# A change to a kernel

A Trainium2 kernel in raw Bass. Each change is traced through the code before it is run; then its result is given, and at the end why.

## The inputs

From the reference program:

~~~python
D_MODEL = 1024
BATCH = 1
SEQ = 512
DEPTH = 1
DEC_BATCH = 1
DEC_SEQ = 64
PAST_LEN = 128
CHUNK = 64
H_M = 4
HD_M = 128
D_M = H_M * HD_M
CONV_W = 4
H_FOX = 8
HD_FOX = 64
D_FOX = H_FOX * HD_FOX
FOX_BLOCK = 128
H_MEM = 4
HD_MEM = 128
D_MEM = H_MEM * HD_MEM
N_MEM = 256
N_BRANCH = 3
SPLIT_SIZES = (D_M, D_M, D_M, D_M, H_M, H_M, D_FOX, D_FOX, D_FOX, H_FOX, D_MEM, N_BRANCH * D_MODEL)
N_IN = 4 * D_M + 2 * H_M + 3 * D_FOX + H_FOX + D_MEM + N_BRANCH * D_MODEL
PEER_HEADS = 8
PEER_DQ = 256
N_KEYS = 128
N_EXPERTS = N_KEYS * N_KEYS
PEER_TOPK = 16
PEER_BLOCK = 256
EPS = 1e-6
kernel_name = 'hybrid_mlstm_fox_peer_stream'
~~~

The reference program's inputs, by name, type and shape:

~~~text
x_prompt: float32 [1, 512, 1024]
x_sample: float32 [1, 64, 1024]
mem_prompt: float32 [1, 256, 1024]
cache_fox_k: float32 [1, 1, 128, 8, 64]
cache_fox_v: float32 [1, 1, 128, 8, 64]
cache_fox_lf: float32 [1, 1, 128, 8]
state_mlstm_c: float32 [1, 1, 4, 128, 128]
state_mlstm_n: float32 [1, 1, 4, 128]
state_mlstm_m: float32 [1, 1, 4]
state_conv: float32 [1, 1, 3, 1024]
cache_mem_k: float32 [1, 1, 256, 4, 128]
cache_mem_v: float32 [1, 1, 256, 4, 128]
norm_mix: float32 [1, 1024]
w_in: float32 [1, 1024, 7184]
conv_w: float32 [1, 4, 1024]
conv_b: float32 [1, 1024]
b_m_i: float32 [1, 4]
b_m_f: float32 [1, 4]
norm_m_head: float32 [1, 512]
b_fox_f: float32 [1, 8]
norm_mem: float32 [1, 1024]
w_mem_kv: float32 [1, 1024, 1024]
w_up_m: float32 [1, 512, 1024]
w_up_f: float32 [1, 512, 1024]
w_up_c: float32 [1, 512, 1024]
w_out: float32 [1, 1024, 1024]
norm_ffn: float32 [1, 1024]
peer_wq: float32 [1, 1024, 2048]
peer_keys: float32 [1, 8, 2, 128, 128]
peer_u: float32 [1, 16384, 1024]
peer_v: float32 [1, 16384, 1024]
norm_final: float32 [1024]
~~~

## The kernel

This version passes the check below. Parts that the changes do not touch are left out, as marked.

~~~python
from contextlib import ExitStack
import concourse.bass as bass
from concourse import mybir
F32 = mybir.dt.float32
BF16 = mybir.dt.bfloat16
U32 = mybir.dt.uint32
ALU = mybir.AluOpType
ACT = mybir.ActivationFunctionType
AX = mybir.AxisListType
P = 128
D = 1024
KT = D // P
TP, TS = 512, 64
T = TP + TS
HALF = T // 2
NTT = 5
NMEM = 256
PAST = 128
HM, HF, HC = 4, 8, 4
FD = 64
NB = 3
EPS = 1e-6
NPH = 8
NKEY = 128
TOPK = 16
NHC = NPH * 2
NCH = 128
GRP = 4
NG = NCH // GRP
SQRT_HM = 128 ** -0.5
N_MEMK, N_MEMV, N_T, N_MV, N_FV, N_SMALL = 4, 4, 24, 4, 4, 1
U_MEMV = N_MEMK
U_T = U_MEMV + N_MEMV
U_MV = U_T + N_T
U_FV = U_MV + N_MV
U_SMALL = U_FV + N_FV
U_MERGE = U_SMALL + N_SMALL
N_JP = 4
N_PER_JP = NB + 2 * NB
U_OUT = U_MERGE + N_JP * N_PER_JP
U_WQ = U_OUT + KT
U_PEER = U_WQ + NHC
U_V = U_PEER + NCH
RAW, RING = 4, 8
MQ, MK, FQ, FK, CQ, MO = 0, 4, 8, 12, 16, 20
C_MIX, C_FFN, C_FIN, C_MEM, C_HEAD, C_CW, C_CB, C_ZB, C_IB = 0, 8, 16, 24, 32, 36, 68, 76, 77
N_PAR = 78
TBLK = 96
NBLK = T // TBLK
GT = 4
BODY = RING
J_G = 6
G_BODY = 2 * BODY
J_END = J_G + T // GT // G_BODY
N_TK = 21
N_MD, N_MA = 13, 13
def attention_items():
    items = [("fox", 2 * hp + hh, qi) for hp in range(HF // 2) for qi in range(NTT) for hh in range(2)]
    return items + [("mem", h, qi) for h in range(HC) for qi in range(NTT)]
def out_slot(kind, h):
    return h // 2 if kind == "fox" else 4 + h
def columns(kind, qi):
    if kind == "mem":
        return NMEM
    return (qi + 1) * P if qi < 4 else PAST + TS
def scale_of(kind):
    return FD ** -0.5 if kind == "fox" else 128 ** -0.5
def out_index(i):
    nf = HF * NTT
    return i // 2 if i < nf else nf // 2 + i - nf
def program(nc, a, o):
    ctx = ExitStack()
    with ctx:
        BASE = (nc.sbuf_base + 63) // 64 * 64
        used = [BASE]
        def place(name, offset, shape, dt):
            return nc.alloc_sbuf_tensor_at(name, shape, dt, offset=offset)
        def sb(name, shape, dt):
            size = 2 if dt == BF16 else 4
            n = size
            for x in shape[1:]:
                n *= x
            t = place(name, used[0], shape, dt)
            used[0] += (n + 31) // 32 * 32
            return t
        def sem(name):
            return ctx.enter_context(nc.semaphore(name))
        ps = ctx.enter_context(nc.psum_tensor("ps", [P, 8, 512], F32))
        xT = sb("xT", [P, KT, T], F32)
        act_hi = sb("act_hi", [P, KT, T], BF16)
        act_lo = sb("act_lo", [P, KT, T], BF16)
# ... lines 92 to 94 left out
        par = sb("par", [P, N_PAR], F32)
# ... lines 96 to 103 left out
        ARENA = used[0]
        proj = place("proj", ARENA, [P, 24, T], F32)
        proj_b = place("proj_b", ARENA, [P, 24, 2, T], BF16)
        mem_x = place("mem_x", ARENA, [P, KT, NMEM], F32)
        mem_sq = place("mem_sq", ARENA + 8192, [P, KT, NMEM], F32)
        mem_h = place("mem_h", ARENA + 16384, [P, KT, NMEM], F32)
        mix_sq = place("mix_sq", ARENA, [P, KT, T], F32)
        mix_h = place("mix_h", ARENA + 24576, [P, KT, T], F32)
# ... lines 112 to 118 left out
        mem_hi = place("mem_hi", V0, [P, KT, NMEM], BF16)
        mem_lo = place("mem_lo", V0 + 4096, [P, KT, NMEM], BF16)
# ... lines 121 to 127 left out
        wk = sb("wk", [P, 5, T], F32)
# ... lines 129 to 146 left out
        S = place("S", ARENA, [P, NTT, NHC, NKEY], F32)
# ... lines 148 to 165 left out
        gsb = place("gsb", ARENA, [P, 2, P, TBLK], F32)
# ... lines 167 to 175 left out
        used[0] = ARENA
        W_hi = sb("W_hi", [P, 2, GRP, T], BF16)
        W_lo = sb("W_lo", [P, 2, GRP, T], BF16)
        Gb = sb("Gb", [P, 2, GRP, T], F32)
        Hb = sb("Hb", [P, 2, GRP, T], F32)
        wb = sb("wb", [P, 2, T], F32)
        fin_sq = sb("fin_sq", [P, KT, T], F32)
        fin_y = sb("fin_y", [P, KT, T], F32)
        gd = nc.dram_tensor("gd", (NCH, P, T), F32, kind="Internal").ap()
        hd = nc.dram_tensor("hd", (NCH, P, T), F32, kind="Internal").ap()
        raw_loaded = [sem(f"raw_loaded{i}") for i in range(RAW)]
        hi_ready, lo_ready, unit_used = sem("hi_ready"), sem("lo_ready"), sem("unit_used")
# ... lines 188 to 190 left out
        n_sq, n_ssq, n_rms, n_inv = sem("n_sq"), sem("n_ssq"), sem("n_rms"), sem("n_inv")
        n_scaled, n_hi, n_lo = sem("n_scaled"), sem("n_hi"), sem("n_lo")
# ... lines 193 to 205 left out
        x2_ready = sem("x2_ready")
        q_evac, s_ready, s_evac = sem("q_evac"), sem("s_ready"), sem("s_evac")
        tk, tk_exp, tk_turned, soft, paired = sem("tk"), sem("tk_exp"), sem("tk_turned"), sem("soft"), sem("paired")
        b_col, b_hot, b_prod, b_evac, b_written = (
            sem("b_col"), sem("b_hot"), sem("b_prod"), sem("b_evac"), [sem("b_written0"), sem("b_written1")])
        h_written = [sem("h_written0"), sem("h_written1")]
        gh_in = [sem("gh_in0"), sem("gh_in1")]
        gelu_done, w_mul, w_hi_done, w_lo_done = sem("gelu_done"), sem("w_mul"), sem("w_hi_done"), sem("w_lo_done")
        v_ready, acc_done = sem("v_ready"), sem("acc_done")
        y_out = sem("y_out")
# ... lines 216 to 218 left out
        def _(sp):
            def load(src, slot, first, need):
                if not first:
                    sp.wait_ge(lo_ready, need)
                sp.dma_start(raw[:, slot, :], src).then_inc(raw_loaded[slot], 16)
            for n in range(RAW):
                load(a["units"][n], n, True, 0)
            with sp.Fori(1, U_PEER // RAW) as i:
                for k in range(RAW):
                    load(a["units"][i * RAW + k], k, False, i * RAW + k - RAW + 1)
            for n in range(U_PEER // RAW * RAW, U_PEER):
                load(a["units"][n], n % RAW, False, n - RAW + 1)
            with sp.Fori(0, NCH // RAW) as i:
                for k in range(RAW):
                    load(a["u_units"][i * RAW + k], (U_PEER + k) % RAW, False, i * RAW + (U_PEER + k - RAW + 1))
            for k in range(2 * GRP):
                load(a["v_units"][k], (U_V + k) % RAW, False, U_V + k - RAW + 1)
            def load_gh(g, pg, need):
                if need is not None:
                    sp.wait_ge(w_mul, need)
                for src, dst in ((gd, Gb), (hd, Hb)):
                    sp.dma_start(dst[:, pg, :, :], src[bass.ds(g * GRP, GRP)].rearrange("c e t -> e c t"))\
                        .then_inc(gh_in[pg], 16)
            def load_group(g, pg):
                load_gh(g, pg, (g - 1) * GRP)
                for k in range(GRP):
                    load(a["v_units"][g * GRP + k], (U_V + k) % RAW, False, g * GRP + (U_V + k - RAW + 1))
            for b in range(2):
                sp.wait_ge(b_written[b], 8 * NBLK)
                sp.wait_ge(h_written[b], 8 * (NCH - 2 * GRP))
            load_gh(0, 0, None)
            load_gh(1, 1, None)
            with sp.Fori(0, (NG - 4) // 2) as i:
                for b in range(2):
                    load_group(i * 2 + 2 + b, b)
            for b in range(2):
                sp.wait_ge(h_written[b], 8 * NCH)
            for g in range(NG - 2, NG):
                load_group(g, g % 2)
            sp.wait_ge(n_scaled, 4 * KT)
            sp.dma_start(o["y"], fin_y[:, :, :]).then_inc(y_out, 16)
            sp.wait_ge(y_out, 16)
        @block.gpsimd
        def _(pool):
            pool.memset(ones[:, :], 1.0).then_inc(consts, 1)
            pool.memset(ident[:, :], 0.0).then_inc(filled, 1)
            pool.memset(identb[:, :], 0.0).then_inc(filled, 1)
            pool.memset(causal[:, :], 1.0).then_inc(filled, 1)
            pool.memset(maskneg[:, :], 0.0).then_inc(filled, 1)
            pool.memset(epsb[:, :], EPS).then_inc(consts, 1)
            pool.memset(oneb[:, :], 1.0).then_inc(consts, 1)
            pool.memset(cum[:, :], 0.0).then_inc(cum_zero, 1)
            pool.iota(iota[:, :], [[1, P]], base=0, channel_multiplier=0,
                      allow_small_or_imprecise_dtypes=True).then_inc(consts, 1)
            pool.wait_ge(filled, 4)
            for m in (ident, identb):
                pool.affine_select(out=m[:, :], in_=m[:, :], compare_op=ALU.not_equal, fill=1.0, base=0,
                                   pattern=[[-1, P]], channel_multiplier=1).then_inc(consts, 1)
            pool.affine_select(out=causal[:, :], in_=causal[:, :], compare_op=ALU.is_ge, fill=0.0, base=0,
                               pattern=[[1, P]], channel_multiplier=-1).then_inc(consts, 1)
            pool.affine_select(out=maskneg[:, :], in_=maskneg[:, :], compare_op=ALU.is_ge, fill=-1e30, base=0,
                               pattern=[[-1, P]], channel_multiplier=1).then_inc(consts, 1)
            def low_half(n, k):
                pool.wait_ge(hi_ready, n + 1)
                pool.tensor_tensor(w_lo[:, k % RING, :], raw[:, k % RAW, :], w_hi[:, k % RING, :],
                                   ALU.subtract).then_inc(lo_ready, 1)
            with pool.Fori(0, U_PEER // RING) as i:
                for k in range(RING):
                    low_half(i * RING + k, k)
            for n in range(U_PEER // RING * RING, U_PEER):
                low_half(n, n)
            with pool.Fori(0, 2 * NCH // RING) as i:
                for k in range(RING):
                    low_half(i * RING + U_PEER + k, U_PEER + k)
        @block.scalar
        def _(act):
# ... lines 295 to 305 left out
            act.dma_start(vc[:, :, :], a["vc"]).then_inc(small_in, 16)
            act.dma_start(kpast[:, :, :], a["kpast"]).then_inc(small_in, 16)
            act.dma_start(vpast[:, :], a["vpast"]).then_inc(small_in, 16)
            def square(i, x, sq):
                act.activation(sq, x, ACT.Square).then_inc(n_sq, 1)
            def root(i, out, sums):
                act.wait_ge(n_ssq, i + 1)
                act.activation(out, sums, ACT.Sqrt, bias=epsb[:, 0:1], scale=1.0 / D).then_inc(n_rms, 1)
            def high(i, h, hi):
                act.wait_ge(n_scaled, KT * (i + 1))
                act.activation(hi, h, ACT.Copy).then_inc(n_hi, 1)
            def high_half(n, k, load_count=None):
                act.wait_ge(raw_loaded[k % RAW], load_count)
                act.activation(w_hi[:, k % RING, :], raw[:, k % RAW, :], ACT.Copy).then_inc(hi_ready, 1)
            def high_unit(n):
                if n >= RING:
                    act.wait_ge(unit_used, n - RING + 1)
                high_half(n, n, 16 * (n // RAW + 1))
            act.wait_ge(consts, 8)
            act.wait_ge(mem_in, 16)
            square(0, mem_x[:, :, :], mem_sq[:, :, :])
            root(0, wk[:, 0, 0:NMEM], ps[:, 4, 0:NMEM])
            act.wait_ge(par_in, 16)
            for n in range(RAW):
                high_unit(n)
            high(0, mem_h[:, :, :], mem_hi[:, :, :])
            act.wait_ge(x_in, 16)
            act.wait_ge(n_lo, 1)
            square(1, xT[:, :, :], mix_sq[:, :, :])
            root(1, wk[:, 1, :].rearrange("p (a b) -> p a b", a=2), ps[:, 0:2, 0:HALF])
            for n in range(RAW, RING):
                high_unit(n)
            high(1, mix_h[:, :, :], act_hi[:, :, :])
            for n in range(RING, RING + U_T):
                high_unit(n)
            act.activation(mvN[:, :, :], ps[:, 4:6, :], ACT.Copy).then_inc(nat_evac, 1)
            with act.Fori(0, N_T // RING) as i:
                for k in range(RING):
                    act.wait_ge(unit_used, i * RING + U_T + k + 1)
                    high_half(None, U_T + k, i * 32 + 16 * ((U_T + RING + k) // RAW + 1))
            act.wait_ge(t_evac, N_MEMK + N_T)
# ... lines 347 to 427 left out
            def out_high(i):
                kind, h, qi = items[i]
                if kind == "fox" and h % 2 == 0:
                    return
                slot, n = out_slot(kind, h), P if qi < 4 else TS
                act.wait_ge(a_pv, i + 1)
                act.activation(proj_b[:, slot, 0, qi * P:qi * P + n], ps[:, 4 + out_index(i) % 2, 0:n],
                               ACT.Copy).then_inc(a_oh, 1)
# ... lines 436 to 451 left out
            for jp in range(N_JP):
                for u in range(N_PER_JP):
# ... lines 454 to 474 left out
                    if u >= NB and (u - NB) % NB == 0 and jp * 2 + (u - NB) // NB > 0:
                        j = jp * 2 + (u - NB) // NB - 1
                        act.wait_ge(g_acc, 2 * (j + 1))
                        act.activation(mg_hi[:, j, :], proj[:, 16 + j % 2, :], ACT.Copy).then_inc(g_mhi, 1)
            act.wait_ge(g_acc, 2 * KT)
            act.activation(mg_hi[:, KT - 1, :], proj[:, 16 + (KT - 1) % 2, :], ACT.Copy).then_inc(g_mhi, 1)
            for n in range(U_OUT, U_WQ):
                high_unit(n + RING)
            act.wait_ge(x2_ready, KT)
            square(2, xT[:, :, :], proj[:, 0:KT, :])
            act.dma_start(keys[:, :, :], a["keysT"]).then_inc(keys_in, 16)
            root(2, wk[:, 1, :].rearrange("p (a b) -> p a b", a=2), ps[:, 0:2, 0:HALF])
            high(2, proj[:, 8:8 + KT, :], act_hi[:, :, :])
            for q in range(NHC):
                n = U_WQ + q
                act.wait_ge(unit_used, n + 1)
                if q >= 2:
                    act.wait_ge(s_ready, q - 1)
# ... lines 493 to 495 left out
            def chunk(j, k, first=False):
                c = j * BODY + k
                act.wait_ge(unit_used, j * BODY + (U_PEER + k + 1))
                if not (first and k < 2):
                    act.wait_ge(h_written[k % 2], j * (16 * BODY // 2) + 16 * (k // 2))
                act.activation(hb[:, k % 2, :].rearrange("p (a b) -> p a b", a=2),
                               ps[:, 2 * (k % 2):2 * (k % 2) + 2, 0:HALF], ACT.Gelu_apprx_tanh).then_inc(gelu_done, 1)
                high_half(None, U_PEER + k, j * 32 + 16 * ((U_PEER + RING + k) // RAW + 1))
                act.wait_ge(gelu_done, j * BODY + (k + 1))
                act.dma_start(hd[bass.ds(c, 1)].rearrange("c e t -> e (c t)"), hb[:, k % 2, :]).then_inc(h_written[k % 2], 16)
            def three_bodies(it, first=False):
                steps = TBLK // GT
                for jj in range(3):
                    for k in range(BODY):
                        chunk(it * 3 + (J_G + jj), k)
                        for e in range(2):
                            s = jj * G_BODY + 2 * k + e
                            b, at = s // steps, (s % steps) * GT
                            act.wait_ge(b_prod, it * (2 * steps) + s + 1)
                            if at == 0 and not first:
                                act.wait_ge(b_written[b], it * 16)
                            act.activation(gsb[:, b, :, at:at + GT].rearrange("p k u -> p u k"),
                                           ps[:, 4 + e, :].rearrange("p (u k) -> p u k", u=GT), ACT.Copy).then_inc(b_evac, 1)
                            if at == TBLK - GT:
                                act.wait_ge(b_evac, it * (2 * steps) + s + 1)
                                act.dma_start(gd[:, :, bass.ds((it * 2 + b) * TBLK, TBLK)].rearrange("k1 k2 t -> k2 k1 t"),
                                              gsb[:, b, :, :]).then_inc(b_written[b], 16)
            for k in range(BODY):
                chunk(0, k, first=True)
            with act.Fori(1, J_G) as j:
# ... lines 526 to 530 left out
            three_bodies(0, first=True)
            with act.Fori(1, NBLK // 2) as it:
                three_bodies(it)
            with act.Fori(J_END, NCH // BODY) as j:
                for k in range(BODY):
                    chunk(j, k)
            def second(g, b, more):
                if g is not None:
                    act.wait_ge(unit_used, g * GRP + (U_V - GRP))
                for k in range(GRP):
                    act.wait_ge(w_mul, (0 if g is None else g * GRP) + k + 1)
                    act.activation(W_hi[:, b, k, :], wb[:, k % 2, :], ACT.Copy).then_inc(w_hi_done, 1)
                if more:
                    for k in range(GRP):
                        act.wait_ge(unit_used, g * GRP + (U_V - GRP + k + 1))
                        high_half(None, U_V + (0 if b else GRP) + k, loads(g, k))
            def loads(g, k):
                return g * 16 + 16 * ((U_V + GRP + k) // RAW + 1)
            second(None, 0, False)
            with act.Fori(0, (NG - 2) // 2) as i:
                for b in range(2):
                    second(i * 2 + (1 + b), (1 + b) % 2, True)
            second(NG - 1, (NG - 1) % 2, False)
            act.wait_ge(acc_done, NG * KT)
            square(3, xT[:, :, :], fin_sq[:, :, :])
            root(3, wb[:, 0, :].rearrange("p (a b) -> p a b", a=2), ps[:, 0:2, 0:HALF])
        @block.vector
        def _(dve):
            def norm(i, x, col, rs, h, hi, lo):
                dve.wait_ge(n_rms, i + 1)
                dve.reciprocal(rs, rs).then_inc(n_inv, 1)
                dve.wait_ge(n_inv, i + 1)
                for k in range(KT):
                    dve.scalar_tensor_tensor(out=h[:, k, :], in0=x[:, k, :], scalar=par[:, col + k:col + k + 1],
                                             in1=rs, op0=ALU.mult, op1=ALU.mult).then_inc(n_scaled, 1)
                if hi is not None:
                    dve.wait_ge(n_hi, i + 1)
                    dve.wait_ge(n_scaled, KT * (i + 1))
                    dve.tensor_tensor(lo, h, hi, ALU.subtract).then_inc(n_lo, 1)
            dve.wait_ge(par_in, 16)
            norm(0, mem_x, C_MEM, wk[:, 0, 0:NMEM], mem_h[:, :, :], mem_hi[:, :, :], mem_lo[:, :, :])
            norm(1, xT, C_MIX, wk[:, 1, :], mix_h[:, :, :], act_hi[:, :, :], act_lo[:, :, :])
            for q in range(N_MEMK):
                dve.wait_ge(unit_used, q + 1)
                dve.tensor_copy(mkT[:, q, :], ps[:, 2 * (q % 2), 0:NMEM]).then_inc(t_evac, 1)
            with dve.Fori(0, N_T // RING) as i:
                for k in range(RING):
# ... lines 578 to 602 left out
            def row(ins, wait=True):
                rd[0] += 1
                ins.then_inc(row_dve, 1)
                if wait:
                    dve.wait_ge(row_dve, rd[0])
# ... lines 608 to 640 left out
                def argument(j):
                    q = 5 * h + j
                    n = TP - P * j if j < 4 else TS
                    rows = P if j < 4 else TS
                    src = ps[0:rows, 2, P * j:TP] if j < 4 else ps[0:rows, 3, 0:TS]
                    if q >= 2:
                        dve.wait_ge(m_acc, q - 1)
                    dve.tensor_scalar(wk[0:rows, j % 2, 0:n], src, cS[0:rows, j, h:h + 1], 0.0, ALU.add,
                                      ALU.min).then_inc(m_arg, 1)
                def weigh(j):
                    q = 5 * h + j
                    n = TP - P * j if j < 4 else TS
                    rows = P if j < 4 else TS
                    buf = wk[0:rows, j % 2, :]
                    dve.wait_ge(m_exp, q + 1)
                    dve.tensor_tensor(buf[:, 0:rows], buf[:, 0:rows], causal[0:rows, 0:rows], ALU.mult).then_inc(m_mask, 1)
                    dve.wait_ge(m_mask, q + 1)
                    dve.wait_ge(m_s, q + 1)
                    dve.scalar_tensor_tensor(out=buf[:, 0:n], in0=ps[0:rows, j % 2, 0:n], scalar=SQRT_HM,
                                             in1=buf[:, 0:n], op0=ALU.mult, op1=ALU.mult).then_inc(m_sw, 1)
# ... lines 661 to 699 left out
            def maxima(i):
                kind, h, qi = items[i]
                n, cols = P if qi < 4 else TS, columns(kind, qi)
                dve.wait_ge(a_sc, i + 1)
                if i >= 2:
                    dve.wait_ge(a_norm, i - 1)
                dve.reduce_max(st[0:n, i % 2, 3:4], ps[0:n, i % 2, 0:cols], AX.X).then_inc(a_max, 1)
                dve.wait_ge(a_max, i + 1)
                dve.tensor_scalar(st[0:n, i % 2, 0:1], st[0:n, i % 2, 3:4], -scale_of(kind), None,
                                  ALU.mult).then_inc(a_neg, 1)
            def out_low(i):
                kind, h, qi = items[i]
                if kind == "fox" and h % 2 == 0:
                    return
                slot, n, x = out_slot(kind, h), P if qi < 4 else TS, out_index(i)
                dve.wait_ge(a_oh, x + 1)
                dve.tensor_tensor(proj_b[:, slot, 1, qi * P:qi * P + n], ps[:, 4 + x % 2, 0:n],
                                  proj_b[:, slot, 0, qi * P:qi * P + n], ALU.subtract).then_inc(a_ol, 1)
            dve.wait_ge(late_out, 6 * 16)
            def queries_apart(hp):
                for hh in range(2):
                    rows = slice(FD * hh, FD * hh + FD)
                    last = dve.tensor_copy(qz[rows, hp % 2, hh, :], proj[rows, FQ + hp, :])
                last.then_inc(q_apart, 1)
# ... lines 724 to 744 left out
            def merged_low(j):
                dve.wait_ge(g_mhi, j + 1)
                dve.tensor_tensor(mg_lo[:, j, :], proj[:, 16 + j % 2, :], mg_hi[:, j, :], ALU.subtract).then_inc(g_mlo, 1)
# ... lines 748 to 765 left out
            for j in range(KT):
                dve.wait_ge(unit_used, U_OUT + j + 1)
                dve.tensor_tensor(two(xT[:, j, :]), ps[:, 2 * (j % 2):2 * (j % 2) + 2, 0:HALF], two(xT[:, j, :]),
                                  ALU.add).then_inc(x2_ready, 1)
            dve.wait_ge(x2_ready, KT)
            norm(2, xT, C_FFN, wk[:, 1, :], proj[:, 8:8 + KT, :], act_hi[:, :, :], act_lo[:, :, :])
            dve.wait_ge(n_lo, 3)
            dve.memset(S[64:128, 4, :, :], 0.0)
            for q in range(NHC):
                dve.wait_ge(s_ready, q + 1)
# ... lines 776 to 780 left out
                def step(ins, wait=True):
                    k[0] += 1
                    ins.then_inc(tk, 1)
                    if wait:
                        dve.wait_ge(tk, i * N_TK + k[0])
                def hold():
                    dve.memset(gs[:, 0, :], 0.0)
# ... lines 788 to 865 left out
            def w_low(c, pg, k):
                dve.wait_ge(w_hi_done, c + 1)
                dve.tensor_tensor(W_lo[:, pg, k, :], wb[:, k % 2, :], W_hi[:, pg, k, :], ALU.subtract).then_inc(w_lo_done, 1)
            def peer_w(g, pg, loads):
                dve.wait_ge(gh_in[pg], loads)
                for k in range(GRP):
                    c = g * GRP + k
                    if k >= 2:
                        dve.wait_ge(w_lo_done, c - 1)
                    dve.tensor_tensor(wb[:, k % 2, :], Hb[:, pg, k, :], Gb[:, pg, k, :], ALU.mult).then_inc(w_mul, 1)
                    if k:
                        w_low(c - 1, pg, k - 1)
                w_low(g * GRP + GRP - 1, pg, GRP - 1)
            def peer_acc(g):
                for d in range(KT):
                    if d < KT - 1:
                        dve.wait_ge(v_ready, g * (KT - 1) + d + 1)
                    else:
                        dve.wait_ge(unit_used, g * GRP + (U_V + GRP))
                    dve.tensor_tensor(two(xT[:, d, :]), ps[:, 4 + 2 * (d % 2):6 + 2 * (d % 2), 0:HALF], two(xT[:, d, :]),
                                      ALU.add).then_inc(acc_done, 1)
            peer_w(0, 0, 32)
            with dve.Fori(0, (NG - 2) // 2) as i:
# ... lines 889 to 898 left out
        @block.tensor
        def _(pe):
            def sums(i, sq, out, n):
                pe.wait_ge(n_sq, i + 1)
                for half in range(len(out)):
                    for k in range(KT):
                        last = pe.matmul(out[half], ones[:, :], sq[:, k, half * n:(half + 1) * n],
                                         start=(k == 0), stop=(k == KT - 1))
                last.then_inc(n_ssq, 1)
            def tile(slot, rhs_hi, rhs_lo, bank, kts=KT, width=P, c0_=0, n=HALF, halves=2):
                for k in range(kts):
                    col = k * width + c0_
                    for w, x in ((w_hi, rhs_hi), (w_hi, rhs_lo), (w_lo, rhs_hi)):
                        for half in range(halves):
                            last = pe.matmul(ps[:, bank + half, 0:n], w[:, slot, col:col + P],
                                             x(k)[:, half * n:(half + 1) * n],
                                             start=(k == 0 and w is w_hi and x is rhs_hi),
                                             stop=(k == kts - 1 and w is w_lo))
                return last
            def natural(first, u, hi, lo, frames, banks):
                n = first + u
                pe.wait_ge(lo_ready, n + 1)
                for (f0, nf), bank in zip(frames, banks):
                    for k2 in range(2):
                        k = 2 * u + k2
                        for x, w in ((hi, w_hi), (lo, w_hi), (hi, w_lo)):
                            last = pe.matmul(ps[0:nf, bank, :], x[:, k, f0:f0 + nf],
                                             w[:, n % RING, k2 * 512:(k2 + 1) * 512],
                                             start=(k == 0 and x is hi and w is w_hi), stop=(k == KT - 1 and w is w_lo))
                last.then_inc(unit_used, 1)
            a_hi, a_lo = (lambda k: act_hi[:, k, :]), (lambda k: act_lo[:, k, :])
            pe.wait_ge(consts, 8)
            sums(0, mem_sq, [ps[:, 4, 0:NMEM]], NMEM)
            sums(1, mix_sq, [ps[:, 0, 0:HALF], ps[:, 1, 0:HALF]], HALF)
            pe.wait_ge(n_lo, 1)
            pe.wait_ge(n_rms, 2)
            for q in range(N_MEMK):
                pe.wait_ge(lo_ready, q + 1)
                if q >= 2:
                    pe.wait_ge(t_evac, q - 1)
                tile(q % RING, lambda k: mem_hi[:, k, :], lambda k: mem_lo[:, k, :], 2 * (q % 2), n=NMEM,
                     halves=1).then_inc(unit_used, 1)
            for u in range(N_MEMV):
                natural(U_MEMV, u, mem_hi, mem_lo, [(0, P), (P, P)], [4, 5])
            pe.wait_ge(n_lo, 2)
            with pe.Fori(0, N_T // RING) as i:
                for k in range(RING):
                    pe.wait_ge(lo_ready, i * RING + U_T + k + 1)
                    pe.wait_ge(t_evac, i * RING + N_MEMK + k - 1)
                    tile((U_T + k) % RING, a_hi, a_lo, 2 * (k % 2)).then_inc(unit_used, 1)
            frames = [(t * P, P) for t in range(4)] + [(TP, TS)]
            pe.wait_ge(nat_evac, 1)
# ... lines 951 to 977 left out
                def scores(j):
                    q = 5 * h + j
                    if j >= 2:
                        pe.wait_ge(m_sw, q - 1)
                    if j < 4:
                        pe.matmul(ps[:, j % 2, 0:TP - P * j], kT[:, P * j:P * (j + 1)], qT[:, P * j:TP],
                                  start=True, stop=True).then_inc(m_s, 1)
                    else:
                        pe.matmul(ps[0:TS, 0, 0:TS], kT[:, TP:T], qT[:, TP:T], start=True, stop=True).then_inc(m_s, 1)
# ... lines 987 to 1041 left out
            def att_values(i):
                kind, h, qi = items[i]
                n, cols = P if qi < 4 else TS, columns(kind, qi)
                blocks = [(b * P, min(P, cols - b * P)) for b in range((cols + P - 1) // P)]
                pe.wait_ge(a_norm, i + 1)
                if i >= 2:
                    pe.wait_ge(a_pt, i - 1)
                for b, (s0, ns) in enumerate(blocks):
                    last = pe.transpose(ps[0:ns, 2 + i % 2, b * P:b * P + n], wk[0:n, i % 2, s0:s0 + ns], ident[0:n, 0:n])
                last.then_inc(a_tr, 1)
# ... lines 1052 to 1102 left out
            for j in range(KT):
                n = U_OUT + j
                pe.wait_ge(lo_ready, n + 1)
                if j >= 2:
                    pe.wait_ge(x2_ready, j - 1)
                tile(n % RING, lambda k: mg_hi[:, k, :], lambda k: mg_lo[:, k, :], 2 * (j % 2)).then_inc(unit_used, 1)
            sums(2, proj[:, 0:KT, :], [ps[:, 0, 0:HALF], ps[:, 1, 0:HALF]], HALF)
            def key_scores(q):
                pe.wait_ge(q_evac, q + 1)
                if q >= 2:
                    pe.wait_ge(s_evac, q - 1)
                for t in range(NTT):
                    n = P if t < 4 else TS
                    bank, col = (4 + 2 * (q % 2), t * P) if t < 4 else (5 + 2 * (q % 2), 0)
                    last = pe.matmul(ps[0:n, bank, col:col + NKEY], qr[:, q % 2, t * P:t * P + n], keys[:, q, :],
                                     start=True, stop=True)
                last.then_inc(s_ready, 1)
            pe.wait_ge(n_lo, 3)
            pe.wait_ge(n_rms, 3)
            pe.wait_ge(keys_in, 16)
            for q in range(NHC):
                n = U_WQ + q
                pe.wait_ge(lo_ready, n + 1)
                if q >= 2:
                    pe.wait_ge(q_evac, q - 1)
                tile(n % RING, a_hi, a_lo, 2 * (q % 2)).then_inc(unit_used, 1)
                if q:
                    key_scores(q - 1)
            key_scores(NHC - 1)
            pe.wait_ge(q_evac, NHC)
            def chunk(j, k, first=False):
                pe.wait_ge(lo_ready, j * BODY + (U_PEER + k + 1))
                if not (first and k < 2):
                    pe.wait_ge(gelu_done, j * BODY + (k - 1))
                tile((U_PEER + k) % RING, a_hi, a_lo, 2 * (k % 2)).then_inc(unit_used, 1)
            def g_step(j, k, e, first=False):
                s = j * G_BODY + (2 * k + e - J_G * G_BODY)
                pe.wait_ge(b_hot, s + 1)
                if not (first and k == 0):
                    pe.wait_ge(b_evac, s - 1)
                for u in range(GT):
                    pe.matmul(ps[:, 4 + e, u * P:(u + 1) * P], hot2[:, e, u, :], hot_hi[:, e, u, :], start=True, stop=False)
                    last = pe.matmul(ps[:, 4 + e, u * P:(u + 1) * P], hot2[:, e, u, :], hot_lo[:, e, u, :],
                                     start=False, stop=True)
                last.then_inc(b_prod, 1)
# ... lines 1148 to 1171 left out
            with pe.Fori(J_END, NCH // BODY) as j:
                for k in range(BODY):
                    chunk(j, k)
            pe.wait_ge(b_evac, T // GT)
            def peer_v(g, b, first=False):
                pe.wait_ge(lo_ready, g * GRP + (U_V + GRP))
                pe.wait_ge(w_lo_done, g * GRP + GRP)
                for d in range(KT):
                    if not (first and d < 2):
                        pe.wait_ge(acc_done, g * KT + d - 1)
                    bank = 4 + 2 * (d % 2)
                    for k in range(GRP):
                        slot = (U_V + b * GRP + k) % RING
                        for w, x in ((w_hi, W_hi), (w_hi, W_lo), (w_lo, W_hi)):
                            for half in range(2):
                                last = pe.matmul(ps[:, bank + half, 0:HALF], w[:, slot, d * P:(d + 1) * P],
                                                 x[:, b, k, half * HALF:(half + 1) * HALF],
                                                 start=(k == 0 and w is w_hi and x is W_hi),
                                                 stop=(k == GRP - 1 and w is w_lo))
                        if d == KT - 1:
                            last.then_inc(unit_used, 1)
                    if d < KT - 1:
                        last.then_inc(v_ready, 1)
            peer_v(0, 0, first=True)
            with pe.Fori(0, (NG - 2) // 2) as i:
                for b in range(2):
                    peer_v(i * 2 + (1 + b), (1 + b) % 2)
            peer_v(NG - 1, (NG - 1) % 2)
            sums(3, fin_sq, [ps[:, 0, 0:HALF], ps[:, 1, 0:HALF]], HALF)
_OUTS = {
    "y": (P, KT, T), "fk": (P, 4, T), "fv_p": (P, 4, 512), "fv_s": (TS, 512), "lf_p": (8, TP), "lf_s": (8, TS),
    "cn_p": (P, HM, P + 1), "m_p": (HM, 1), "conv_p": (P, KT, 3), "memk": (P, HC, NMEM),
    "memv": (P, 2, 512), "cn_s": (P, HM, P + 1), "m_s": (HM, 1), "conv_s": (P, KT, 3),
}
def kernel(**x):
# ... lines 1207 to 1212 left out
    def channels(v):
        return v.reshape((-1, P) + v.shape[1:]).swapaxes(0, 1)
    def tiles(w, width=P):
        k, c = w.shape
        return w.reshape(k // P, P, c // width, width).transpose(2, 1, 0, 3).reshape(c // width, P, -1)
    def pairs(w):
        return w.reshape(4, 2, P, 512).transpose(0, 2, 1, 3).reshape(4, P, 1024)
# ... lines 1220 to 1237 left out
    par = np.zeros((P, N_PAR), f32)
    for col, name in ((C_MIX, "norm_mix"), (C_FFN, "norm_ffn"), (C_FIN, "norm_final"), (C_MEM, "norm_mem")):
# ... lines 1240 to 1264 left out
    a = {k: nc.dram_tensor(f"in_{k}", v.shape, mybir.dt.from_np(v.dtype), kind="ExternalInput").ap()
         for k, v in ins.items()}
    o = {k: nc.dram_tensor(f"out_{k}", s, F32, kind="ExternalOutput").ap() for k, s in _OUTS.items()}
# ... lines 1268 to 1270 left out
    def rows(v):
        return v.transpose(2, 1, 0).reshape(v.shape[2], -1)
# ... lines 1273 to 1289 left out
~~~

## The check

Each version is built for the chip and then run in the instruction-level simulator with its race detector on. The run must end, and the outputs must be finite and agree with the reference within bounds. A version can fail by a data race, a semaphore race, a deadlock, NaN or inf, wrong values, a read of memory that it has not written, or a refusal by the build. The simulator fills memory that was never written with NaN and refuses most reads of bytes that still belong to an earlier tile.

## Change 1, to the kernel above

~~~diff
--- before.py
+++ after.py
@@ -52,6 +52,7 @@
 J_G = 6
 G_BODY = 2 * BODY
 J_END = J_G + T // GT // G_BODY
+PIECES = 8
 N_TK = 21
 N_MD, N_MA = 13, 13
 def attention_items():
@@ -176,12 +177,12 @@
         used[0] = ARENA
         W_hi = sb("W_hi", [P, 2, GRP, T], BF16)
         W_lo = sb("W_lo", [P, 2, GRP, T], BF16)
-        Gb = sb("Gb", [P, 2, GRP, T], F32)
+        Gb = sb("Gb", [P, 2, NBLK, GRP, TBLK], F32)
         Hb = sb("Hb", [P, 2, GRP, T], F32)
         wb = sb("wb", [P, 2, T], F32)
         fin_sq = sb("fin_sq", [P, KT, T], F32)
         fin_y = sb("fin_y", [P, KT, T], F32)
-        gd = nc.dram_tensor("gd", (NCH, P, T), F32, kind="Internal").ap()
+        gd = nc.dram_tensor("gd", (NBLK, P, NCH, TBLK), F32, kind="Internal").ap()
         hd = nc.dram_tensor("hd", (NCH, P, T), F32, kind="Internal").ap()
         raw_loaded = [sem(f"raw_loaded{i}") for i in range(RAW)]
         hi_ready, lo_ready, unit_used = sem("hi_ready"), sem("lo_ready"), sem("unit_used")
@@ -231,22 +232,24 @@
             with sp.Fori(0, NCH // RAW) as i:
                 for k in range(RAW):
                     load(a["u_units"][i * RAW + k], (U_PEER + k) % RAW, False, i * RAW + (U_PEER + k - RAW + 1))
-            for k in range(2 * GRP):
+            for k in range(GRP):
                 load(a["v_units"][k], (U_V + k) % RAW, False, U_V + k - RAW + 1)
             def load_gh(g, pg, need):
                 if need is not None:
                     sp.wait_ge(w_mul, need)
-                for src, dst in ((gd, Gb), (hd, Hb)):
-                    sp.dma_start(dst[:, pg, :, :], src[bass.ds(g * GRP, GRP)].rearrange("c e t -> e c t"))\
-                        .then_inc(gh_in[pg], 16)
+                sp.dma_start(Gb[:, pg, :, :, :].rearrange("e b c t -> e b (c t)"),
+                             gd[:, :, bass.ds(g * GRP, GRP), :].rearrange("b e c t -> e b (c t)")).then_inc(gh_in[pg], 16)
+                sp.dma_start(Hb[:, pg, :, :], hd[bass.ds(g * GRP, GRP)].rearrange("c e t -> e c t")).then_inc(gh_in[pg], 16)
             def load_group(g, pg):
                 load_gh(g, pg, (g - 1) * GRP)
                 for k in range(GRP):
                     load(a["v_units"][g * GRP + k], (U_V + k) % RAW, False, g * GRP + (U_V + k - RAW + 1))
             for b in range(2):
-                sp.wait_ge(b_written[b], 8 * NBLK)
+                sp.wait_ge(b_written[b], NBLK // 2 * PIECES * 16)
                 sp.wait_ge(h_written[b], 8 * (NCH - 2 * GRP))
             load_gh(0, 0, None)
+            for k in range(GRP, 2 * GRP):
+                load(a["v_units"][k], (U_V + k) % RAW, False, U_V + k - RAW + 1)
             load_gh(1, 1, None)
             with sp.Fori(0, (NG - 4) // 2) as i:
                 for b in range(2):
@@ -255,9 +258,10 @@
                 sp.wait_ge(h_written[b], 8 * NCH)
             for g in range(NG - 2, NG):
                 load_group(g, g % 2)
-            sp.wait_ge(n_scaled, 4 * KT)
-            sp.dma_start(o["y"], fin_y[:, :, :]).then_inc(y_out, 16)
-            sp.wait_ge(y_out, 16)
+            for k in range(0, KT, 2):
+                sp.wait_ge(n_scaled, 3 * KT + k + 2)
+                sp.dma_start(o["y"][:, k:k + 2, :], fin_y[:, k:k + 2, :]).then_inc(y_out, 16)
+            sp.wait_ge(y_out, KT // 2 * 16)
         @block.gpsimd
         def _(pool):
             pool.memset(ones[:, :], 1.0).then_inc(consts, 1)
@@ -306,14 +310,18 @@
             act.dma_start(vc[:, :, :], a["vc"]).then_inc(small_in, 16)
             act.dma_start(kpast[:, :, :], a["kpast"]).then_inc(small_in, 16)
             act.dma_start(vpast[:, :], a["vpast"]).then_inc(small_in, 16)
-            def square(i, x, sq):
-                act.activation(sq, x, ACT.Square).then_inc(n_sq, 1)
+            def square(x, sq, ready=None):
+                for k in range(KT):
+                    if ready:
+                        act.wait_ge(*ready(k))
+                    act.activation(sq[:, k, :], x[:, k, :], ACT.Square).then_inc(n_sq, 1)
             def root(i, out, sums):
                 act.wait_ge(n_ssq, i + 1)
                 act.activation(out, sums, ACT.Sqrt, bias=epsb[:, 0:1], scale=1.0 / D).then_inc(n_rms, 1)
             def high(i, h, hi):
-                act.wait_ge(n_scaled, KT * (i + 1))
-                act.activation(hi, h, ACT.Copy).then_inc(n_hi, 1)
+                for k in range(KT):
+                    act.wait_ge(n_scaled, KT * i + k + 1)
+                    act.activation(hi[:, k, :], h[:, k, :], ACT.Copy).then_inc(n_hi, 1)
             def high_half(n, k, load_count=None):
                 act.wait_ge(raw_loaded[k % RAW], load_count)
                 act.activation(w_hi[:, k % RING, :], raw[:, k % RAW, :], ACT.Copy).then_inc(hi_ready, 1)
@@ -323,19 +331,19 @@
                 high_half(n, n, 16 * (n // RAW + 1))
             act.wait_ge(consts, 8)
             act.wait_ge(mem_in, 16)
-            square(0, mem_x[:, :, :], mem_sq[:, :, :])
+            square(mem_x, mem_sq)
             root(0, wk[:, 0, 0:NMEM], ps[:, 4, 0:NMEM])
             act.wait_ge(par_in, 16)
             for n in range(RAW):
                 high_unit(n)
-            high(0, mem_h[:, :, :], mem_hi[:, :, :])
+            high(0, mem_h, mem_hi)
             act.wait_ge(x_in, 16)
-            act.wait_ge(n_lo, 1)
-            square(1, xT[:, :, :], mix_sq[:, :, :])
+            act.wait_ge(n_lo, KT)
+            square(xT, mix_sq)
             root(1, wk[:, 1, :].rearrange("p (a b) -> p a b", a=2), ps[:, 0:2, 0:HALF])
             for n in range(RAW, RING):
                 high_unit(n)
-            high(1, mix_h[:, :, :], act_hi[:, :, :])
+            high(1, mix_h, act_hi)
             for n in range(RING, RING + U_T):
                 high_unit(n)
             act.activation(mvN[:, :, :], ps[:, 4:6, :], ACT.Copy).then_inc(nat_evac, 1)
@@ -480,11 +488,10 @@
             act.activation(mg_hi[:, KT - 1, :], proj[:, 16 + (KT - 1) % 2, :], ACT.Copy).then_inc(g_mhi, 1)
             for n in range(U_OUT, U_WQ):
                 high_unit(n + RING)
-            act.wait_ge(x2_ready, KT)
-            square(2, xT[:, :, :], proj[:, 0:KT, :])
+            square(xT, proj[:, 0:KT, :], lambda k: (x2_ready, k + 1))
             act.dma_start(keys[:, :, :], a["keysT"]).then_inc(keys_in, 16)
             root(2, wk[:, 1, :].rearrange("p (a b) -> p a b", a=2), ps[:, 0:2, 0:HALF])
-            high(2, proj[:, 8:8 + KT, :], act_hi[:, :, :])
+            high(2, proj[:, 8:8 + KT, :], act_hi)
             for q in range(NHC):
                 n = U_WQ + q
                 act.wait_ge(unit_used, n + 1)
@@ -503,23 +510,31 @@
                 high_half(None, U_PEER + k, j * 32 + 16 * ((U_PEER + RING + k) // RAW + 1))
                 act.wait_ge(gelu_done, j * BODY + (k + 1))
                 act.dma_start(hd[bass.ds(c, 1)].rearrange("c e t -> e (c t)"), hb[:, k % 2, :]).then_inc(h_written[k % 2], 16)
+            def write_piece(blk, b, piece, evacuated):
+                rows = slice(piece * (NCH // PIECES), (piece + 1) * (NCH // PIECES))
+                act.wait_ge(b_evac, evacuated)
+                act.dma_start(gd[bass.ds(blk, 1), :, rows, :].rearrange("o e c t -> (o e) (c t)"),
+                              gsb[:, b, rows, :].rearrange("e c t -> e (c t)")).then_inc(b_written[b], 16)
+            steps = TBLK // GT
             def three_bodies(it, first=False):
-                steps = TBLK // GT
                 for jj in range(3):
                     for k in range(BODY):
                         chunk(it * 3 + (J_G + jj), k)
+                        at_chunk = jj * BODY + k
                         for e in range(2):
-                            s = jj * G_BODY + 2 * k + e
+                            s = 2 * at_chunk + e
                             b, at = s // steps, (s % steps) * GT
                             act.wait_ge(b_prod, it * (2 * steps) + s + 1)
-                            if at == 0 and not first:
-                                act.wait_ge(b_written[b], it * 16)
+                            if at == 0 and b == 0 and not first:
+                                act.wait_ge(b_written[0], it * (PIECES * 16))
+                            if at == 0 and b == 1 and not first:
+                                act.wait_ge(b_written[1], it * (PIECES * 16))
                             act.activation(gsb[:, b, :, at:at + GT].rearrange("p k u -> p u k"),
                                            ps[:, 4 + e, :].rearrange("p (u k) -> p u k", u=GT), ACT.Copy).then_inc(b_evac, 1)
-                            if at == TBLK - GT:
-                                act.wait_ge(b_evac, it * (2 * steps) + s + 1)
-                                act.dma_start(gd[:, :, bass.ds((it * 2 + b) * TBLK, TBLK)].rearrange("k1 k2 t -> k2 k1 t"),
-                                              gsb[:, b, :, :]).then_inc(b_written[b], 16)
+                        if at_chunk < PIECES and not first:
+                            write_piece(it * 2 - 1, 1, at_chunk, it * (2 * steps))
+                        if steps // 2 <= at_chunk < steps // 2 + PIECES:
+                            write_piece(it * 2, 0, at_chunk - steps // 2, it * (2 * steps) + steps)
             for k in range(BODY):
                 chunk(0, k, first=True)
             with act.Fori(1, J_G) as j:
@@ -531,9 +546,11 @@
             three_bodies(0, first=True)
             with act.Fori(1, NBLK // 2) as it:
                 three_bodies(it)
-            with act.Fori(J_END, NCH // BODY) as j:
-                for k in range(BODY):
-                    chunk(j, k)
+            for k in range(BODY):
+                if k < 4:
+                    for piece in range(k * PIECES // 4, (k + 1) * PIECES // 4):
+                        write_piece(NBLK - 1, 1, piece, T // GT)
+                chunk(J_END, k)
             def second(g, b, more):
                 if g is not None:
                     act.wait_ge(unit_used, g * GRP + (U_V - GRP))
@@ -551,8 +568,7 @@
                 for b in range(2):
                     second(i * 2 + (1 + b), (1 + b) % 2, True)
             second(NG - 1, (NG - 1) % 2, False)
-            act.wait_ge(acc_done, NG * KT)
-            square(3, xT[:, :, :], fin_sq[:, :, :])
+            square(xT, fin_sq, lambda k: (acc_done, (NG - 1) * KT + k + 1))
             root(3, wb[:, 0, :].rearrange("p (a b) -> p a b", a=2), ps[:, 0:2, 0:HALF])
         @block.vector
         def _(dve):
@@ -560,16 +576,16 @@
                 dve.wait_ge(n_rms, i + 1)
                 dve.reciprocal(rs, rs).then_inc(n_inv, 1)
                 dve.wait_ge(n_inv, i + 1)
-                for k in range(KT):
-                    dve.scalar_tensor_tensor(out=h[:, k, :], in0=x[:, k, :], scalar=par[:, col + k:col + k + 1],
-                                             in1=rs, op0=ALU.mult, op1=ALU.mult).then_inc(n_scaled, 1)
-                if hi is not None:
-                    dve.wait_ge(n_hi, i + 1)
-                    dve.wait_ge(n_scaled, KT * (i + 1))
-                    dve.tensor_tensor(lo, h, hi, ALU.subtract).then_inc(n_lo, 1)
+                for k in range(KT + 1):
+                    if k < KT:
+                        dve.scalar_tensor_tensor(out=h[:, k, :], in0=x[:, k, :], scalar=par[:, col + k:col + k + 1],
+                                                 in1=rs, op0=ALU.mult, op1=ALU.mult).then_inc(n_scaled, 1)
+                    if k and hi is not None:
+                        dve.wait_ge(n_hi, KT * i + k)
+                        dve.tensor_tensor(lo[:, k - 1, :], h[:, k - 1, :], hi[:, k - 1, :], ALU.subtract).then_inc(n_lo, 1)
             dve.wait_ge(par_in, 16)
-            norm(0, mem_x, C_MEM, wk[:, 0, 0:NMEM], mem_h[:, :, :], mem_hi[:, :, :], mem_lo[:, :, :])
-            norm(1, xT, C_MIX, wk[:, 1, :], mix_h[:, :, :], act_hi[:, :, :], act_lo[:, :, :])
+            norm(0, mem_x, C_MEM, wk[:, 0, 0:NMEM], mem_h, mem_hi, mem_lo)
+            norm(1, xT, C_MIX, wk[:, 1, :], mix_h, act_hi, act_lo)
             for q in range(N_MEMK):
                 dve.wait_ge(unit_used, q + 1)
                 dve.tensor_copy(mkT[:, q, :], ps[:, 2 * (q % 2), 0:NMEM]).then_inc(t_evac, 1)
@@ -768,8 +784,8 @@
                 dve.tensor_tensor(two(xT[:, j, :]), ps[:, 2 * (j % 2):2 * (j % 2) + 2, 0:HALF], two(xT[:, j, :]),
                                   ALU.add).then_inc(x2_ready, 1)
             dve.wait_ge(x2_ready, KT)
-            norm(2, xT, C_FFN, wk[:, 1, :], proj[:, 8:8 + KT, :], act_hi[:, :, :], act_lo[:, :, :])
-            dve.wait_ge(n_lo, 3)
+            norm(2, xT, C_FFN, wk[:, 1, :], proj[:, 8:8 + KT, :], act_hi, act_lo)
+            dve.wait_ge(n_lo, 3 * KT)
             dve.memset(S[64:128, 4, :, :], 0.0)
             for q in range(NHC):
                 dve.wait_ge(s_ready, q + 1)
@@ -872,7 +888,9 @@
                     c = g * GRP + k
                     if k >= 2:
                         dve.wait_ge(w_lo_done, c - 1)
-                    dve.tensor_tensor(wb[:, k % 2, :], Hb[:, pg, k, :], Gb[:, pg, k, :], ALU.mult).then_inc(w_mul, 1)
+                    dve.tensor_tensor(wb[:, k % 2, :].rearrange("p (b t) -> p b t", b=NBLK),
+                                      Hb[:, pg, k, :].rearrange("p (b t) -> p b t", b=NBLK),
+                                      Gb[:, pg, :, k, :], ALU.mult).then_inc(w_mul, 1)
                     if k:
                         w_low(c - 1, pg, k - 1)
                 w_low(g * GRP + GRP - 1, pg, GRP - 1)
@@ -882,7 +900,7 @@
                         dve.wait_ge(v_ready, g * (KT - 1) + d + 1)
                     else:
                         dve.wait_ge(unit_used, g * GRP + (U_V + GRP))
-                    dve.tensor_tensor(two(xT[:, d, :]), ps[:, 4 + 2 * (d % 2):6 + 2 * (d % 2), 0:HALF], two(xT[:, d, :]),
+                    dve.tensor_tensor(two(xT[:, d, :]), ps[:, 2 * (d % 4):2 * (d % 4) + 2, 0:HALF], two(xT[:, d, :]),
                                       ALU.add).then_inc(acc_done, 1)
             peer_w(0, 0, 32)
             with dve.Fori(0, (NG - 2) // 2) as i:
@@ -899,14 +917,16 @@
         @block.tensor
         def _(pe):
             def sums(i, sq, out, n):
-                pe.wait_ge(n_sq, i + 1)
-                for half in range(len(out)):
-                    for k in range(KT):
+                for k in range(KT):
+                    pe.wait_ge(n_sq, KT * i + k + 1)
+                    for half in range(len(out)):
                         last = pe.matmul(out[half], ones[:, :], sq[:, k, half * n:(half + 1) * n],
                                          start=(k == 0), stop=(k == KT - 1))
                 last.then_inc(n_ssq, 1)
-            def tile(slot, rhs_hi, rhs_lo, bank, kts=KT, width=P, c0_=0, n=HALF, halves=2):
+            def tile(slot, rhs_hi, rhs_lo, bank, kts=KT, width=P, c0_=0, n=HALF, halves=2, ready=None):
                 for k in range(kts):
+                    if ready is not None:
+                        pe.wait_ge(n_lo, ready + k + 1)
                     col = k * width + c0_
                     for w, x in ((w_hi, rhs_hi), (w_hi, rhs_lo), (w_lo, rhs_hi)):
                         for half in range(halves):
@@ -930,17 +950,16 @@
             pe.wait_ge(consts, 8)
             sums(0, mem_sq, [ps[:, 4, 0:NMEM]], NMEM)
             sums(1, mix_sq, [ps[:, 0, 0:HALF], ps[:, 1, 0:HALF]], HALF)
-            pe.wait_ge(n_lo, 1)
             pe.wait_ge(n_rms, 2)
             for q in range(N_MEMK):
                 pe.wait_ge(lo_ready, q + 1)
                 if q >= 2:
                     pe.wait_ge(t_evac, q - 1)
                 tile(q % RING, lambda k: mem_hi[:, k, :], lambda k: mem_lo[:, k, :], 2 * (q % 2), n=NMEM,
-                     halves=1).then_inc(unit_used, 1)
+                     halves=1, ready=None if q else 0).then_inc(unit_used, 1)
             for u in range(N_MEMV):
                 natural(U_MEMV, u, mem_hi, mem_lo, [(0, P), (P, P)], [4, 5])
-            pe.wait_ge(n_lo, 2)
+            pe.wait_ge(n_lo, 2 * KT)
             with pe.Fori(0, N_T // RING) as i:
                 for k in range(RING):
                     pe.wait_ge(lo_ready, i * RING + U_T + k + 1)
@@ -1117,7 +1136,6 @@
                     last = pe.matmul(ps[0:n, bank, col:col + NKEY], qr[:, q % 2, t * P:t * P + n], keys[:, q, :],
                                      start=True, stop=True)
                 last.then_inc(s_ready, 1)
-            pe.wait_ge(n_lo, 3)
             pe.wait_ge(n_rms, 3)
             pe.wait_ge(keys_in, 16)
             for q in range(NHC):
@@ -1125,7 +1143,7 @@
                 pe.wait_ge(lo_ready, n + 1)
                 if q >= 2:
                     pe.wait_ge(q_evac, q - 1)
-                tile(n % RING, a_hi, a_lo, 2 * (q % 2)).then_inc(unit_used, 1)
+                tile(n % RING, a_hi, a_lo, 2 * (q % 2), ready=None if q else 2 * KT).then_inc(unit_used, 1)
                 if q:
                     key_scores(q - 1)
             key_scores(NHC - 1)
@@ -1173,13 +1191,14 @@
                 for k in range(BODY):
                     chunk(j, k)
             pe.wait_ge(b_evac, T // GT)
+            pe.wait_ge(gelu_done, NCH)
             def peer_v(g, b, first=False):
                 pe.wait_ge(lo_ready, g * GRP + (U_V + GRP))
                 pe.wait_ge(w_lo_done, g * GRP + GRP)
                 for d in range(KT):
-                    if not (first and d < 2):
-                        pe.wait_ge(acc_done, g * KT + d - 1)
-                    bank = 4 + 2 * (d % 2)
+                    if not (first and d < 4):
+                        pe.wait_ge(acc_done, g * KT + d - 3)
+                    bank = 2 * (d % 4)
                     for k in range(GRP):
                         slot = (U_V + b * GRP + k) % RING
                         for w, x in ((w_hi, W_hi), (w_hi, W_lo), (w_lo, W_hi)):
~~~

### Trace

1. The diff, in order.
- `PIECES = 8`.
- `Gb` becomes [P, 2, 6, 4, 96] and `gd` becomes (6, P, 128, 96); byte counts are unchanged.
- SP: v units 4..7 load after `load_gh(0, 0, None)`, `load_gh` has new patterns, the `b_written` target changes, and `y` leaves in four DMAs.
- Scalar: `square` and `high` work per k slice (`n_sq`, `n_hi` count KT per norm); squares 2 and 3 wait per slice on `x2_ready` and `acc_done`.
- Scalar: gsb leaves in 8 pieces per block; the last body is unrolled.
- Vector: `norm` produces lo per slice (`n_lo` counts KT); `peer_w` reads the new Gb layout; `peer_acc` uses banks 0..7.
- Tensor: `sums` waits per k, with k outside and half inside; `tile` gains `ready`; two `n_lo` waits go; `peer_v` rotates over four bank pairs, with an added wait on `gelu_done`.

2. gd layout. `gsb[:, b, rows, :]` holds e on partitions, then c, then t, and the piece goes to `gd[blk, :, rows, :]` as "(o e) (c t)" with 16 rows by 96. The load takes "e b (c t)" into Gb [e, b, c, t]. `peer_w` views Hb and wb as (b t) with 6 × 96 = 576 and reads `Gb[:, pg, :, k, :]` as [b, t]. The orders agree, and all are SBUF operands with partitions in dim 0.

3. Piece counts. steps = 96/4 = 24, so one `three_bodies` has 24 chunks and 48 steps; b = 0 fills in chunks 0..11 and b = 1 in 12..23. Block 2·it leaves at chunks 12..19 after `b_evac` ≥ 48·it + 24. Block 2·it − 1 leaves at chunks 0..7 of the next trip after `b_evac` ≥ 48·it. Refill of b = 0 at chunk 0, it = 1, waits 128 = 8 × 16, exactly all issued on `b_written[0]`. Refill of b = 1 at chunk 12 waits 128, all issued in chunks 0..7. For it = 2 both are 256. Block 5 leaves in the unrolled last body, after `b_evac` ≥ 144 = T // GT. Each semaphore ends at 3 × 128 = 384, which is SP's `NBLK // 2 * PIECES * 16`. Every wait is for the full sum of what has been issued, so the DMA warning about partial counts is met.

4. Does the last body deadlock with SP? J_END = 6 + 144/16 = 15, so `chunk(15, k)` converts v unit k. Units 0..3 are loaded before SP's `b_written` wait. All pieces are issued before `chunk(J_END, 3)`, and `h_written` ≥ 960 needs 60 chunks per parity, c ≤ 119, issued earlier. SP then loads Gb and units 4..7, which chunks 4..7 need. No cycle.

5. Gb on gsb's bytes: gsb is 98304 bytes from ARENA and Gb starts at ARENA + 18432. `load_gh(0, ...)` follows `b_written` ≥ 384 on both, so every gsb read has landed. W_hi and wb are written only after `gh_in`. Closed.

6. Norm counts. lo at k − 1 waits `n_hi` ≥ 8i + k; the scalar raised that after `n_scaled` ≥ 8i + k, so h and hi are both complete. Mix squares overwrite mem_h only after `n_lo` ≥ 8. The q = 0 tiles wait `n_lo` ≥ 1..8 and 17..24, covering all slices before q = 1. Root's reads of banks 0 and 1 are fenced by `n_rms` ≥ 2 and ≥ 3. The y pieces wait 26, 28, 30, 32 on `n_scaled`. These hold.

7. Square 2 writes `proj[:, k, :]` after `x2_ready` ≥ k + 1. Is anything still reading slots 0..7? The attention outputs in proj_b there are read by tensor work preceding the U_OUT tiles, and `x2_ready` follows such a tile. mg_hi's placement is left out, so nothing is rested on it.

8. `sums(2, ...)` writes banks 0 and 1. Who last read them? Vector's x2 loop reads `ps[:, 2 * (j % 2):2 * (j % 2) + 2, 0:HALF]`: j = 6 reads banks 0 and 1, j = 7 banks 2 and 3. On the tensor queue, tile 7 waits `x2_ready` ≥ j − 1 = 6, so adds j = 0..5 are done and j = 6 is not covered. Directly after the loop stands `sums(2, ...)`, whose k = 0 waits `n_sq` ≥ 17.

9. Does `n_sq` = 17 carry add j = 6? It comes from square 2's first slice, whose wait is `(x2_ready, k + 1)` with k = 0, hence `x2_ready` ≥ 1. The scalar's earlier `high_unit(n + RING)` for n = U_OUT + 7 waits `unit_used` ≥ U_OUT + 8, which is tile 7's end; that is tensor progress and says nothing of vector's add 6. Before the change `act.wait_ge(x2_ready, KT)` stood ahead of the only n_sq increment for this norm, which ordered all eight adds. The wait for add 6 now reaches the tensor engine only at k = 6, through `n_sq` ≥ 23, after k = 0..5 have already written bank 0 with `start=True` and onward.

10. So the first matmul of `sums(2)` into bank 0 and vector's add j = 6, reading banks 0 and 1, have no chain between them. The Trainium skill's PSUM page says engines are independent here: a tensor write and a vector read of one bank and quadrant must be kept apart by semaphore, since the hardware does not arbitrate. In ordinary timing add 6 runs under tile 7 and is probably finished, but no wait says so; a detector that follows semaphore order reports it.

11. The same form at the end. `peer_v` puts d = 4 in banks 0 and 1 (2·(4 % 4)). In the last group d = 7 waits `acc_done` ≥ g·8 + 4, covering d = 0..3 only. `sums(3)` at k = 0 waits `n_sq` ≥ 25, which needs only `acc_done` ≥ 31·8 + 1. The vector read of d = 4 in banks 0 and 1 is unordered with that write too. Within the groups, the rotation itself is sound: g·8 + d − 3 covers the use four steps earlier, and `gelu_done` ≥ 128 with `b_evac` ≥ 144 clears the old users before d = 0.

12. `sums` with halves inside k: halves 0 and 1 lie in different banks, so the two open accumulation groups do not clear each other's written bits. Closed.

13. Weighing: layouts, counts, DMA targets and liveness hold. The first fault met is the tensor write of banks 0 and 1 in `sums(2)`, unordered with vector's add j = 6; `sums(3)` against d = 4 follows. The forecast is a data race on PSUM, with the reservation that the accesses may not overlap in simulated time.

Verdict before the run: it fails with a data race (chance of passing: 15 in 100).

### Result

The version failed with a data race.

~~~text
PsumBankConflict: PSUM bank conflict (core 0): PE WRITE(ps) and the earlier DVE READ(ps) both use PSUM bank 0, partitions 0-31, and nothing orders them: the earlier instruction is DVE instruction #618 and engine PE is only synchronized with DVE instructions through #617.
Prior Instruction I-4472 : DVE TensorTensor wait:S[unit_used]>=84 out=[dt.float32@xT_49_set+3456:[[4608, 128], [1, 576]]] in=[dt.float32@ps_set:[[4096, 128], [512, 2], [1, 288]], dt.float32@xT_49_set+3456:[[4608, 128], [1, 576]]] op=AluOpType.add  update:S[x2_ready]++1
Current Instruction I-9253 :  PE Matmult wait:S[n_sq]>=17 out=[dt.float32@ps_set:[[4096, 128], [1, 288]]] in=[dt.float32@proj_64_set:[[13824, 128], [1, 288]], dt.float32@ones_56_set:[[128, 128], [1, 128]]] start_tensor_calc=True stop_tensor_calc=False tile_size=(128, 128) tile_position=(0, 0) 
~~~

## Trying a fix

Steps 8 to 10 found it: DVE #618 is the bank 0 read of add j = 6, PE reaches only #617, and `n_sq` >= 17 carries `x2_ready` >= 1. A repair that keeps the sums in banks 0 and 1 must give PE seven x2 adds before `sums(2)` and, for step 11, 253 counts of `acc_done` before `sums(3)`.

~~~diff
--- before.py
+++ after.py
@@ -1126,4 +1126,5 @@
                     pe.wait_ge(x2_ready, j - 1)
                 tile(n % RING, lambda k: mg_hi[:, k, :], lambda k: mg_lo[:, k, :], 2 * (j % 2)).then_inc(unit_used, 1)
+            pe.wait_ge(x2_ready, KT - 1)
             sums(2, proj[:, 0:KT, :], [ps[:, 0, 0:HALF], ps[:, 1, 0:HALF]], HALF)
             def key_scores(q):
@@ -1217,4 +1218,5 @@
                     peer_v(i * 2 + (1 + b), (1 + b) % 2)
             peer_v(NG - 1, (NG - 1) % 2)
+            pe.wait_ge(acc_done, (NG - 1) * KT + 5)
             sums(3, fin_sq, [ps[:, 0, 0:HALF], ps[:, 1, 0:HALF]], HALF)
 _OUTS = {
~~~

The seventh `x2_ready` increment is add j = 6, and 31 * 8 + 5 = 253 counts `acc_done` through d = 4 of the last group, so banks 0 and 1 are released both times. Neither add needs anything from the sums that follow, so no cycle arises, and the squares stay per slice. Later increments follow the counted ones on the same engine. The remaining risk is a second fault that this one hid, in the piecewise `gd` writes or in left-out lines. Chance of passing: 84 in 100.

The patched version passed the check.

The run confirms that with both waits the kernel passes; it was not run on a chip. The patch cures the fault: seven x2 adds and 253 counts of `acc_done` are exactly what banks 0 and 1 need. It gives up the overlap of the first sums with adds up to j = 6 and up to d = 4; squares stay per slice. No run tested the `sums(3)` wait alone.

## Why change 1 failed

The rule is in the message and on the PSUM page of the Trainium skill: a tensor write and a vector read of one bank and quadrant need a semaphore, and the hardware does not arbitrate. Before the change, `act.wait_ge(x2_ready, KT)` and `act.wait_ge(acc_done, NG * KT)` stood ahead of the squares and ordered all the adds. On a chip an overlap raises PSUM_COLLISION and gives wrong data; whether the timing overlaps there was not run.

The trace in hindsight. The forecast was right, and steps 8 to 10 decided it. Step 7 leaves mg_hi's placement open, and step 10's remark that add 6 "runs under tile 7" is a timing guess; the failure rests on missing order, not on it, which settles step 13's reservation about overlap. Step 11's second fault was not reached by the failing run; the patched version closes it with a wait of its own before `sums(3)`.

To carry over. When one wait for a whole stage is split into waits per slice, list what else the whole wait ordered, here the vector reads of the PSUM banks that the next matmuls overwrite. Check the first slice's count against the last reader of each bank.
